# A change to a kernel

A Trainium2 kernel in Tile for eight cores. Each change is traced through the code before it is run; then its result is given, and at the end why.

## The inputs

From the reference program:

~~~python
D_MODEL = 1024
BATCH = 1
SEQ = 1024
DEPTH = 2
CHUNK = 64
HEAD_DIM = 64
A_Q_HEADS = 6
A_KV_HEADS = 2
A_GROUP = A_Q_HEADS // A_KV_HEADS
WINDOW = 128
A_PREV_CHUNKS = WINDOW // CHUNK - 1
A_BAND = (A_PREV_CHUNKS + 1) * CHUNK
B_HEADS = 6
B_QK_DIM = 32
B_V_DIM = 2 * B_QK_DIM
Q_BLOCK = 128
POOL_WINDOWS = (2, 4, 8, 16)
C_GROUPS = len(POOL_WINDOWS)
C_GROUP_DIM = 64
A_WIDTH = A_Q_HEADS * HEAD_DIM
B_WIDTH = B_HEADS * B_V_DIM
C_WIDTH = C_GROUPS * C_GROUP_DIM
MIX_WIDTH = A_WIDTH + B_WIDTH + C_WIDTH
IN_SPLITS = (A_Q_HEADS * HEAD_DIM, A_KV_HEADS * HEAD_DIM, A_KV_HEADS * HEAD_DIM,
             B_HEADS * 2 * B_QK_DIM, B_HEADS * 2 * B_QK_DIM, B_WIDTH, C_WIDTH)
IN_WIDTH = sum(IN_SPLITS)
IN_OFFSETS = tuple(int(v) for v in np.cumsum(IN_SPLITS)[:-1])
N_REL_BUCKETS = 32
REL_MAX_DISTANCE = 128
N_ATTN_HEADS = A_Q_HEADS + B_HEADS
D_FF = 2816
CONV_WIDTH = 3
LN_EPS = 1e-5
SUBLN_EPS = 1e-5
NEG_INF = -1e30
ALPHA = (2 * DEPTH) ** 0.25
def setup_float32(seed: int = 0) -> dict:
    key = jax.random.key(0)
    ks = jax.random.split(key, 24)
    f32 = jnp.float32
    nrm = lambda k, shape, sc: jax.random.normal(k, shape, f32) * sc
    return {
        'x': nrm(ks[0], (BATCH, SEQ, D_MODEL), 1.0),
        'w_in': nrm(ks[1], (DEPTH, D_MODEL, IN_WIDTH), D_MODEL ** -0.5),
        'a_sink': nrm(ks[2], (DEPTH, A_Q_HEADS), 0.5),
        'lam_q1': nrm(ks[3], (DEPTH, B_QK_DIM), 0.1),
        'lam_k1': nrm(ks[4], (DEPTH, B_QK_DIM), 0.1),
        'lam_q2': nrm(ks[5], (DEPTH, B_QK_DIM), 0.1),
        'lam_k2': nrm(ks[6], (DEPTH, B_QK_DIM), 0.1),
        'b_subln_g': 1.0 + nrm(ks[7], (DEPTH, B_V_DIM), 0.02),
        'c_pool_w': nrm(ks[8], (DEPTH, C_GROUPS, C_GROUP_DIM, C_GROUP_DIM), C_GROUP_DIM ** -0.5),
        'c_scale': 1.0 + nrm(ks[9], (DEPTH, C_WIDTH), 0.1),
        'w_o': nrm(ks[10], (DEPTH, MIX_WIDTH, D_MODEL), BETA * MIX_WIDTH ** -0.5),
        'ln1_g': 1.0 + nrm(ks[11], (DEPTH, D_MODEL), 0.02),
        'ln1_b': nrm(ks[12], (DEPTH, D_MODEL), 0.02),
        'w_up': nrm(ks[13], (DEPTH, D_MODEL, 2 * D_FF), D_MODEL ** -0.5),
        'conv_w': nrm(ks[14], (DEPTH, CONV_WIDTH, 2 * D_FF), CONV_WIDTH ** -0.5),
        'conv_b': nrm(ks[15], (DEPTH, 2 * D_FF), 0.02),
        'w_down': nrm(ks[16], (DEPTH, D_FF, D_MODEL), BETA * D_FF ** -0.5),
        'ln2_g': 1.0 + nrm(ks[17], (DEPTH, D_MODEL), 0.02),
        'ln2_b': nrm(ks[18], (DEPTH, D_MODEL), 0.02),
        'rel_bias': nrm(ks[19], (N_REL_BUCKETS, N_ATTN_HEADS), 0.5),
    }
def setup_float32(seed=0):
    import zlib
    import numpy as np
    out = dict(_drawn_inputs(seed))
    spreads = {}
    factors = {'a_sink': 8.0,
     'lam_q1': 8.0,
     'lam_k1': 3.223,
     'lam_q2': 3.785,
     'lam_k2': 3.257,
     'b_subln_g': 8.0,
     'conv_b': 6.463}
    for name, (base, spread) in spreads.items():
        noise = np.random.default_rng([zlib.crc32(name.encode()), seed]).standard_normal(out[name].shape)
        drawn = base * np.exp(spread * noise) if base else spread * noise
        out[name] = jnp.asarray(drawn.astype(out[name].dtype))
    for name, factor in factors.items():
        out[name] = (out[name] * factor).astype(out[name].dtype)
    return out
def setup_inputs():
    return {k: jnp.asarray(v).astype(jnp.bfloat16) for k, v in setup_float32(0).items()}
~~~

## The kernel

This version passes the check below.

~~~python
import math
from contextlib import ExitStack
import numpy as np
import concourse.bass as bass
from concourse import mybir
BF = mybir.dt.bfloat16
F32 = mybir.dt.float32
AF = mybir.ActivationFunctionType
ALU = mybir.AluOpType
AX = mybir.AxisListType
NP_BF = mybir.dt.np(BF) if hasattr(mybir.dt, "np") else None
ENG = {mybir.EngineType.PE, mybir.EngineType.Activation, mybir.EngineType.DVE, mybir.EngineType.Pool,
       mybir.EngineType.SP}
GROUP = [list(range(8))]
NEG = -1e30
ALPHA = 4.0 ** 0.25
FT = [(0, 128), (128, 128), (256, 96)]
def input_shard_spec():
    c = ("core_a", "core_b", "hbm")
    return {"x": (None, c, None), "w_down": (None, c, None)}
def _bucket(rel):
    n = np.abs(rel)
    large = 8 + (np.log(np.maximum(n, 1).astype(np.float32) / np.float32(8))
                 / np.float32(math.log(16)) * np.float32(8)).astype(np.int32)
    large = np.minimum(large, 15)
    return np.where(rel > 0, 16, 0) + np.where(n < 8, n, large)
def _consts():
    import ml_dtypes
    bf = ml_dtypes.bfloat16
    ident = np.eye(128, dtype=np.float32)
    anti = ident[::-1].copy()
    onehot = np.zeros((32, 384), np.float32)
    b = _bucket(np.arange(384) - 255)
    onehot[b, np.arange(384)] = 1.0
    qq = np.arange(128)[:, None]
    m = np.arange(256)[None, :]
    mask_b = np.where((qq < 64) & (m >= 192), NEG, 0.0)
    ok = np.where(qq < 64, (m >= 64) & (m < 192), m >= 128)
    mask_a = np.where(ok, 0.0, NEG)
    mask_a0 = np.where(ok & (m >= 128), 0.0, NEG)
    masks = np.concatenate([mask_b, mask_a0, mask_b, mask_a], 1).reshape(128, 2, 512)
    masks = np.ascontiguousarray(masks.transpose(1, 0, 2))
    cnt = np.zeros((2, 128, 2, 128), np.float32)
    for i in range(2):
        for tl in range(2):
            for g in range(2):
                w = (2, 4, 8, 16)[tl * 2 + g]
                t = np.arange(128) + 1 + i * 128
                cnt[i, g * 64:(g + 1) * 64, tl, :] = 1.0 / np.minimum(t, w)
    flag = np.zeros((2, 128, 1), np.float32)
    flag[1] = 1.0
    misc = np.concatenate([cnt.reshape(2, 128, 256), flag], 2)
    return (np.concatenate([ident, anti], 1).astype(bf), onehot.astype(bf), masks.astype(bf), misc)
def kernel(tc, ins, outs):
    nc = tc.nc
    c_id, c_oh, c_mask, c_misc = _consts()
    d_id = nc.inline_tensor(c_id, name="k_id")
    d_oh = nc.inline_tensor(c_oh, name="k_oh")
    d_mask = nc.inline_tensor(c_mask, name="k_mask")
    d_misc = nc.inline_tensor(c_misc, name="k_misc")
    pid = nc.partition_id()
    prev = (pid + 7) % 8
    notfirst = (pid + 7) // 8
    with (
        tc.sbuf_pool(name="const", bufs=1) as cp,
        tc.sbuf_pool(name="w", bufs=1) as wp,
        tc.sbuf_pool(name="act", bufs=1) as ap,
        tc.sbuf_pool(name="work", bufs=2) as wk,
        tc.sbuf_pool(name="small", bufs=4) as sm,
        tc.psum_pool(name="ps", bufs=1) as pp,
        tc.tile_pool(name="dram", bufs=1, space=bass.MemoryType.DRAM) as dp,
        tc.manual_schedule(engines=ENG),
    ):
        def bank(b, nb=1, dt=F32):
            n = 512 * nb * (1 if dt == F32 else 2)
            return pp.tile([128, n], dt, name=f"b{b}", tag=f"b{b}_{nb}_{dt}", offset=2048 * b)
        class Coll:
            def __init__(self, outs_, sems):
                self.st, self.outs, self.got = ExitStack(), outs_, set()
                self.cc = self.st.enter_context(tc.collective(replica_groups=GROUP, shared_outs=outs_, sems=sems))
            def send(self, i, src, **kw):
                self.cc.remote_dma_broadcast_einops(self.outs[i], src, remote_sem=self.cc.sems[i], **kw)
            def acquire(self, i):
                self.got.add(i)
                self.cc.wait_inc(self.cc.sems[i], 16, acquire=[self.outs[i]])
            def close(self):
                for i in range(len(self.outs)):
                    if i not in self.got:
                        self.acquire(i)
                self.st.close()
        def open_kv():
            halall = ap.tile([128, 8, 288], BF, name="halall")
            kvall = ap.tile([128, 2, 8, 384], BF, name="kvall", tag="xa")
            return halall, kvall, Coll([halall[:], kvall[:, 0], kvall[:, 1]], 3)
        kvs = open_kv()
        oh = cp.tile([32, 384], BF, name="oh")
        nc.scalar.dma_start(out=oh[:], in_=d_oh[:, :])
        rb = cp.tile([32, 12], BF, name="rb")
        nc.scalar.dma_start(out=rb[:], in_=ins["rel_bias"][:, :])
        ids = cp.tile([128, 256], BF, name="ids")
        nc.scalar.dma_start(out=ids[:], in_=d_id[:, :])
        ident, anti = ids[:, 0:128], ids[:, 128:256]
        x_sb = ap.tile([128, 1024], BF, name="x_sb", tag="mixT")
        nc.sync.dma_start(out=x_sb[:], in_=ins["x"][0])
        WG = ((384, 640), (1792, 2048), (1024, 1792), (0, 384), (640, 1024))
        def load_win(l, groups=WG, w=None):
            if w is None:
                w = wp.tile([128, 8, 2048], BF, name="w_in", tag="w_in")
            src = ins["w_in"][l].rearrange("(k p) n -> p k n", p=128)
            for a, b in groups:
                nc.sync.dma_start(out=w[:, :, a:b], in_=src[:, :, a:b])
            return w
        w_in = {0: load_win(0, WG[:2])}
        mask = cp.tile([128, 512], BF, name="mask")
        sq_ = nc.gpsimd
        rb15 = cp.tile([128, 12], BF, name="rb15")
        warmj = cp.tile([128, 512], BF, name="junk")
        nc.vector.memset(warmj[:].bitcast(F32), 0.0)
        sq_.dma_start(out=rb15[:], in_=ins["rel_bias"][15:16, :].to_broadcast([128, 12]))
        nc.gpsimd.dma_start(out=mask[:], in_=d_mask[bass.ds(notfirst, 1), :, :].rearrange("o p f -> p (o f)"))
        misc = cp.tile([128, 257], F32, name="misc")
        nc.gpsimd.dma_start(out=misc[:], in_=d_misc[bass.ds(notfirst, 1), :, :].rearrange("o p f -> p (o f)"))
        sink = cp.tile([128, 2, 6], BF, name="sink")
        sq_.dma_start(out=sink[:], in_=ins["a_sink"][:, :].unsqueeze(0).to_broadcast([128, 2, 6]))
        lams = cp.tile([128, 4, 2, 32], BF, name="lams")
        rows = cp.tile([70, 128], BF, name="rows")
        cvr = cp.tile([8, 704], BF, name="cvr")
        wbd = cp.tile([128, 2, 2, 128], BF, name="wbd")
        nc.vector.memset(wbd[:].rearrange("p a b c -> p (a b c)").bitcast(F32), 0.0)
        def load_lams():
            for i, n in enumerate(("lam_q1", "lam_k1", "lam_q2", "lam_k2")):
                sq_.dma_start(out=lams[:, i], in_=ins[n][:, :].unsqueeze(0).to_broadcast([128, 2, 32]))
        def load_rows():
            for i in range(2):
                sq_.dma_start(out=wbd[64 * i:64 * i + 64, :, :, 64 * i:64 * i + 64].rearrange("p l t d -> p (l t) d"),
                              in_=ins["c_pool_w"][:, :, :, :].rearrange("l (t g) c d -> g c (l t) d", g=2)[i])
            sq_.dma_start(out=rows[64:68, :], in_=ins["c_scale"][:, :].rearrange("l (k p) -> (l k) p", p=128))
            sq_.dma_start(out=rows[68:70, 0:64], in_=ins["b_subln_g"][:, :])
            sq_.dma_start(out=rows[68:70, 64:128], in_=ins["b_subln_g"][:, :])
            for i, n in enumerate(("ln1_g", "ln1_b", "ln2_g", "ln2_b")):
                sq_.dma_start(out=rows[16 * i:16 * i + 16, :], in_=ins[n][:, :].rearrange("l (k p) -> (l k) p", p=128))
        gB = cp.tile([128, 1024], BF, name="gB")
        bB = cp.tile([128, 1024], BF, name="bB")
        def load_late():
            for gu in range(2):
                off = pid * 352 + 2816 * gu
                nc.sync.dma_start(out=cvr[0:6, 352 * gu:352 * gu + 352],
                                  in_=ins["conv_w"][:, :, :].rearrange("l i n -> (l i) n")[:, bass.ds(off, 352)])
                nc.sync.dma_start(out=cvr[6:8, 352 * gu:352 * gu + 352], in_=ins["conv_b"][:, bass.ds(off, 352)])
            nc.sync.dma_start(out=gB[:], in_=ins["ln2_g"][1:2, :].to_broadcast([128, 1024]))
            nc.sync.dma_start(out=bB[:], in_=ins["ln2_b"][1:2, :].to_broadcast([128, 1024]))
        def gate(dst, after):
            nc.gpsimd.tensor_copy(dst, after)
        def load_wo(l, after):
            wo = wp.tile([128, 8, 1024], BF, name="w_o", tag="w_o")
            gate(wo[:, 0, 0:1], after)
            nc.sync.dma_start(out=wo[:], in_=ins["w_o"][l].rearrange("(k p) n -> p k n", p=128))
            return wo
        def load_wu(l):
            wu = wp.tile([128, 8, 704], BF, name="w_up", tag="w_up")
            src = ins["w_up"][l].rearrange("(k p) n -> p k n", p=128)
            for gu in range(2):
                nc.sync.dma_start(out=wu[:, :, 352 * gu:352 * gu + 352],
                                  in_=src[:, :, bass.ds(pid * 352 + 2816 * gu, 352)])
            return wu
        def load_wd(l, after):
            wd = wp.tile([128, 3, 1024], BF, name="w_dn", tag="w_dn")
            gate(wd[:, 0, 0:1], after)
            nc.sync.dma_start(out=wd[:, 0:2, :], in_=ins["w_down"][l, 0:256, :].rearrange("(k p) n -> p k n", p=128))
            nc.sync.dma_start(out=wd[0:96, 2, :], in_=ins["w_down"][l, 256:352, :])
            return wd
        w_o, w_u, w_d = {}, {}, {}
        mhalf = cp.tile([128, 8], F32, name="mhalf")
        nc.vector.memset(mhalf[:], -0.5)
        junk = warmj
        mone = cp.tile([128, 1], F32, name="mone")
        nc.vector.memset(mone[:], -1.0)
        tiny = cp.tile([128, 2], F32, name="tiny")
        nc.vector.memset(tiny[:], 0.0)
        qbp = cp.tile([128, 12, 128], BF, name="qbp")
        nc.vector.memset(qbp[:].rearrange("p a b -> p (a b)").bitcast(F32), 0.0)
        akx = cp.tile([128, 2, 2, 192], BF, name="akx")
        nc.vector.memset(akx[:].rearrange("p a b c -> p (a b c)").bitcast(F32), 0.0)
        def warm(n, b=7):
            p = bank(b)
            for _ in range(n):
                nc.tensor.matmul(p[:], junk[:, 0:128], junk[:], start=True, stop=True)
        def table(f):
            nc.scalar.activation(tiny[:, 1:2], tiny[:, 0:1], f)
        def transpose_in(src, evac, b0):
            for j in range(4):
                p = bank(b0 + j, 1, BF)
                for k in (2 * j, 2 * j + 1):
                    nc.tensor.transpose(p[:, (k - 2 * j) * 128:(k - 2 * j + 1) * 128], src[k // 4][:, k % 4 * 128:(k % 4 + 1) * 128], ident)
                evac(p, j)
        table(AF.Exp)
        warm(5)
        p = bank(6)
        nc.tensor.matmul(p[0:12, 0:384], rb[:], oh[:], start=True, stop=True)
        lsb = cp.tile([12, 384], BF, name="lsb")
        nc.vector.tensor_copy(lsb[:], p[0:12, 0:384])
        ldr = dp.tile([12, 384], BF, name="ldr")
        nc.sync.dma_start(out=ldr[:], in_=lsb[:])
        load_win(0, WG[2:3], w_in[0])
        near = ap.tile([128, 12, 256], BF, name="near", tag="actT")
        lap = ldr[:]
        def load_near(h0):
            nc.sync.dma_start(out=near[:, h0:h0 + 6], in_=bass.AP(lap.tensor, lap.offset + h0 * 384, [[1, 128], [384, 6], [1, 256]]))
        load_near(0)
        load_near(6)
        load_win(0, WG[3:], w_in[0])
        xT = ap.tile([128, 8, 128], BF, name="xT", tag="xT", bufs=2)
        def ev0(p, j):
            dst = xT[:, 2 * j:2 * j + 2, :].rearrange("p k s -> p (k s)")
            (nc.scalar.copy if j % 2 else nc.vector.tensor_copy)(dst, p[:, 0:256])
        transpose_in((x_sb[:, 0:512], x_sb[:, 512:1024]), ev0, 0)
        warm(6)
        biasA = cp.tile([128, 6, 256], BF, name="biasA")
        biasB = cp.tile([128, 6, 1024], BF, name="biasB")
        fulls = [ap.tile([128, 4, 1920], BF, name="full", tag="xb"), wp.tile([128, 2, 1920], BF, name="full2", tag="w_o")]
        neg2 = float(np.array([NEG, NEG], dtype=c_id.dtype).view(np.float32)[0])
        for f, (h0, nh) in zip(fulls, ((0, 4), (4, 2))):
            for h in range(nh):
                nc.gpsimd.memset(f[:, h, 1024:1920].bitcast(F32), neg2)
            src = rb15[:, 6 + h0:6 + h0 + nh].unsqueeze(2).to_broadcast([128, nh, 768])
            if h0:
                nc.vector.tensor_copy(f[:, :, 0:768], src)
            else:
                nc.scalar.copy(f[:, :, 0:768], src)
        def bias_a():
            for g in range(3):
                p = bank((4, 5, 7)[g])
                nc.tensor.matmul(p[:], anti, near[:, 2 * g:2 * g + 2, :], start=True, stop=True)
                nc.vector.tensor_tensor(out=biasA[:, 2 * g:2 * g + 2, :], in0=p[:].rearrange("p (a b) -> p a b", a=2),
                                        in1=mask[:, 256:512].unsqueeze(1).to_broadcast([128, 2, 256]), op=ALU.add)
        def bias_b():
            for g in range(3):
                full = fulls[g // 2][:, 2 * (g % 2):2 * (g % 2) + 2, :]
                p = bank((4, 5, 7)[g])
                nc.tensor.matmul(p[:], anti, near[:, 6 + 2 * g:8 + 2 * g, :], start=True, stop=True)
                nc.vector.tensor_tensor(out=full[:, :, 768:1024], in0=p[:].rearrange("p (a b) -> p a b", a=2),
                                        in1=mask[:, 0:256].unsqueeze(1).to_broadcast([128, 2, 256]), op=ALU.add)
                cpy = (nc.vector.tensor_copy, nc.scalar.copy, nc.vector.tensor_copy)[g]
                cpy(biasB[:, 2 * g:2 * g + 2, :], full[:, :, bass.ds((7 - pid) * 128, 1024)])
        vec = cp.tile([128, 70], F32, name="vec")
        lam_init = [0.8 - 0.6 * math.exp(-0.3 * l) for l in range(2)]
        def vec_params():
            p = bank(7, 1, BF)
            nc.tensor.transpose(p[:, 0:70], rows[:, :], ident[0:70, 0:70])
            nc.vector.tensor_copy(vec[:], p[:, 0:70])
            nc.vector.tensor_scalar_mul(vec[:, 64:68], vec[:, 64:68], 1.0 / ALPHA)
            for l in range(2):
                nc.vector.tensor_scalar_mul(vec[:, 68 + l:69 + l], vec[:, 68 + l:69 + l],
                                            8.0 * (1.0 - lam_init[l]) / ALPHA)
        cv = cp.tile([128, 2, 3, 8], F32, name="cv")
        def conv_params():
            p = bank(6, 1, BF)
            for gu in range(2):
                for t, (o, n) in enumerate(FT):
                    i = gu * 3 + t
                    nc.tensor.transpose(p[0:n, i * 8:i * 8 + 8], cvr[:, 352 * gu + o:352 * gu + o + n], ident[0:8, 0:8])
            pv = p[:, 0:48].rearrange("p (g t c) -> p g t c", g=2, t=3)
            nc.vector.tensor_copy(cv[:, :, 0:2, :], pv[:, :, 0:2, :])
            nc.vector.tensor_copy(cv[0:96, :, 2, :], pv[0:96, :, 2, :])
        lt = cp.tile([128, 2, 2, 32], F32, name="lt")
        ls = cp.tile([128, 2, 2], F32, name="ls")
        neglam = cp.tile([128, 2], F32, name="neglam")
        def lam_params():
            for i in range(2):
                nc.vector.tensor_tensor(out=lt[:, i], in0=lams[:, 2 * i], in1=lams[:, 2 * i + 1], op=ALU.mult)
            nc.vector.tensor_reduce(out=ls[:], in_=lt[:], axis=AX.X, op=ALU.add)
            nc.scalar.activation(ls[:], ls[:], AF.Exp)
            nc.vector.tensor_tensor(out=neglam[:], in0=ls[:, 1], in1=ls[:, 0], op=ALU.subtract)
            for l in range(2):
                nc.vector.tensor_scalar_add(neglam[:, l:l + 1], neglam[:, l:l + 1], -lam_init[l])
        def layer_norm(z):
            st = sm.tile([128, 2, 6], F32, name="st")
            mv = sm.tile([128, 2], F32, name="mv")
            rs = sm.tile([128, 2], F32, name="rsd")
            for h in range(2):
                nc.vector.bn_stats(out=st[:, h, :], in_=z[h][:])
            nc.vector.bn_aggr(out=mv[:], in_=st[:].rearrange("p a b -> p (a b)"))
            nc.vector.tensor_scalar_add(rs[:, 0:1], mv[:, 1:2], 1e-5 / ALPHA ** 2)
            nc.gpsimd.tensor_tensor(out=rs[:, 0:1], in0=rs[:, 0:1], in1=mhalf[:, 0:1], op=ALU.pow)
            nc.vector.scalar_tensor_tensor(out=rs[:, 1:2], in0=mv[:, 0:1], scalar=-1.0, in1=rs[:, 0:1],
                                           op0=ALU.mult, op1=ALU.mult)
            return mv, rs
        def normed(z, rs, dt):
            n = [wk.tile([128, 512], dt, name=f"nrm{h}", tag=f"nrm{h}", bufs=1) for h in range(2)]
            nc.scalar.activation(n[0][:], z[0][:], AF.Identity, bias=rs[:, 1:2], scale=rs[:, 0:1])
            nc.vector.tensor_scalar(n[1][:], z[1][:], rs[:, 0:1], rs[:, 1:2], op0=ALU.mult, op1=ALU.add)
            return n
        def ln_T(z, gcol, bcol, warmup):
            mv, rs = layer_norm(z)
            warm(warmup)
            n = normed(z, rs, BF)
            xt = ap.tile([128, 8, 128], BF, name="xT", tag="xT", bufs=2)
            def ev(p, j):
                for k in (2 * j, 2 * j + 1):
                    src = p[:, (k - 2 * j) * 128:(k - 2 * j + 1) * 128]
                    g, b = vec[:, gcol + k:gcol + k + 1], vec[:, bcol + k:bcol + k + 1]
                    if j % 2:
                        nc.vector.tensor_scalar(xt[:, k, :], src, g, b, op0=ALU.mult, op1=ALU.add)
                    else:
                        nc.scalar.activation(xt[:, k, :], src, AF.Identity, bias=b, scale=g)
            transpose_in(n, ev, 2)
            return xt
        def residual(z, xt):
            for k in range(8):
                nc.tensor.matmul(z[k // 4][:, k % 4 * 128:(k % 4 + 1) * 128], xt[:, k, :], ident, start=(k % 4 == 0), stop=False,
                                 skip_group_check=True)
        for l in range(2):
            w = w_in[l]
            HK, HV, HC = 0, 128, 256
            KT, VB = 0, 384
            hal = ap.tile([128, 288], BF, name="hal")
            kv = ap.tile([128, 768], BF, name="kv")
            def projT(dst, cols):
                for k in range(8):
                    nc.tensor.matmul(dst, cols(k), xT[:, k, :], start=(k == 0), stop=(k == 7))
            def projR(dst, a, b):
                for k in range(8):
                    nc.tensor.matmul(dst, xT[:, k, :], w[:, k, a:b], start=(k == 0), stop=(k == 7))
            p = bank(6)
            projT(p[:, 0:128], lambda k: w[:, k, 384:512])
            projR(p[:, 128:256], 512, 640)
            nc.vector.tensor_copy(hal[:, HK:HK + 256], p[:, 0:256])
            cx = wk.tile([128, 2, 144], F32, name="cx")
            p = bank(7)
            for j in range(2):
                projT(p[:, j * 128:(j + 1) * 128], lambda k: w[:, k, 1792 + 128 * j:1920 + 128 * j])
            pv = p[:, 0:256].rearrange("p (t s) -> p t s", t=2)
            nc.vector.tensor_copy(hal[:, HC:HC + 32].rearrange("p (t s) -> p t s", t=2), pv[:, :, 112:128])
            nc.scalar.copy(cx[:, :, 16:144], pv)
            halall, kvall, cc = kvs
            cc.send(0, hal[:], repeat="R p f -> S p R f")
            for g in range(2):
                for e in range(2):
                    nc.gpsimd.tensor_copy(akx[64 * e:64 * e + 64, g, e, 64:192], hal[64 * g:64 * g + 64, HK:HK + 128])
            vpx = ap.tile([128, 128], BF, name="vpx")
            nc.gpsimd.memset(vpx[0:64, :], 0.0)
            if l == 0:
                warm(9, 3)
            p = bank(0)
            for j in range(3):
                projT(p[:, j * 128:(j + 1) * 128], lambda k: w[:, k, 1024 + 128 * j:1152 + 128 * j])
            nc.vector.tensor_copy(kv[:, KT:KT + 384], p[:, 0:384])
            cc.send(1, kv[:, KT:KT + 384], repeat="R p f -> S p R f")
            if l == 1:
                cc.acquire(0)
            def v_proj():
                p = bank(1)
                projR(p[:, 0:384], 1408, 1792)
                nc.scalar.copy(kv[:, VB:VB + 384], p[:, 0:384])
                cc.send(2, kv[:, VB:VB + 384], repeat="R p f -> S p R f")
                cc.close()
            if l == 0:
                v_proj()
                load_lams()
                bias_a()
            hk = ap.tile([128, 64], BF, name="hk")
            nc.vector.tensor_copy(hk[:], halall[:, bass.ds(prev, 1), HK + 64:HK + 128].rearrange("p o f -> p (o f)"))
            for g in range(2):
                for e in range(2):
                    nc.vector.tensor_copy(akx[64 * e:64 * e + 64, g, e, 0:64], hk[64 * g:64 * g + 64, :])
            nc.vector.tensor_copy(vpx[64:128, :], halall[64:128, bass.ds(prev, 1), HV:HV + 128].rearrange("p o f -> p (o f)"))
            nc.vector.tensor_scalar_mul(
                cx[:, :, 0:16],
                halall[:, bass.ds(prev, 1), HC:HC + 32].rearrange("p o (t s) -> p (o t) s", t=2), misc[:, 256:257])
            nc.vector.tensor_copy(biasA[:, :, 0], sink[:, l, :])
            if l == 0:
                bias_b()
            qa = ap.tile([128, 3, 128], BF, name="qa")
            p = bank(2)
            for j in range(3):
                projT(p[:, j * 128:(j + 1) * 128], lambda k: w[:, k, 128 * j:128 * j + 128])
            nc.scalar.mul(qa[:].rearrange("p a b -> p (a b)"), p[:, 0:384], 0.125)
            mixT = ap.tile([128, 8, 128], BF, name="mixT", tag="mixT")
            s2 = wk.tile([128, 2, 144], F32, name="s2")
            s4 = wk.tile([128, 2, 144], F32, name="s4")
            eng = nc.gpsimd
            eng.tensor_add(s2[:, :, 1:144], cx[:, :, 1:144], cx[:, :, 0:143])
            eng.tensor_add(s4[:, :, 3:144], s2[:, :, 3:144], s2[:, :, 1:142])
            s8 = wk.tile([128, 144], F32, name="s8")
            s16 = wk.tile([128, 144], F32, name="s16")
            eng.tensor_add(s8[:, 7:144], s4[:, 1, 7:144], s4[:, 1, 3:140])
            eng.tensor_add(s16[:, 15:144], s8[:, 15:144], s8[:, 7:136])
            mean = wk.tile([128, 2, 128], F32, name="mean")
            mi = misc[:, 0:256].rearrange("p (t s) -> p t s", t=2)
            eng.tensor_mul(mean[0:64, 0, :], s2[0:64, 0, 16:144], mi[0:64, 0, :])
            eng.tensor_mul(mean[64:128, 0, :], s4[64:128, 0, 16:144], mi[64:128, 0, :])
            eng.tensor_mul(mean[0:64, 1, :], s8[0:64, 16:144], mi[0:64, 1, :])
            eng.tensor_mul(mean[64:128, 1, :], s16[64:128, 16:144], mi[64:128, 1, :])
            yc = wk.tile([128, 2, 128], BF, name="yc")
            eng.tensor_sub(yc[:], mean[:], cx[:, :, 16:144])
            nmA = sm.tile([128, 6], F32, name="nmA")
            sA = sm.tile([128, 6], F32, name="sA")
            pA = ap.tile([128, 6, 256], BF, name="pA")
            for g in range(2):
                s = bank(4 + 2 * g, 2)
                for j in range(3):
                    h = 3 * g + j
                    o = s[:, j * 256:(j + 1) * 256]
                    nc.tensor.matmul(o, ident, biasA[:, h, :], start=True, stop=False, skip_group_check=True)
                    nc.tensor.matmul(o[:, 64:256], qa[:, h // 2, :], akx[:, g, h % 2, :],
                                     start=False, stop=True, skip_group_check=True)
                sv = s[:, 0:768].rearrange("p (j m) -> p j m", j=3)
                nc.vector.tensor_reduce(out=nmA[:, 3 * g:3 * g + 3], in_=sv, axis=AX.X, op=ALU.max, negate=True)
                for j in range(3):
                    h = 3 * g + j
                    nc.scalar.activation(pA[:, h, :], sv[:, j, :], AF.Exp, bias=nmA[:, h:h + 1],
                                         accum_out=sA[:, h:h + 1])
            p = bank(3)
            for j in range(3):
                projT(p[:, j * 128:(j + 1) * 128], lambda k: w[:, k, 640 + 128 * j:768 + 128 * j])
            qn = ap.tile([128, 3, 128], BF, name="qn")
            nc.vector.tensor_scalar_mul(qn[:].rearrange("p a b -> p (a b)"), p[:, 0:384], 32.0 ** -0.5)
            for b in range(4):
                e = nc.vector if b < 2 else nc.gpsimd
                e.tensor_copy(qbp[32 * b:32 * b + 32].rearrange("p (j b) s -> p j b s", b=4)[:, :, b, :],
                              qn[32 * b:32 * b + 32])
            if l == 1:
                v_proj()
            if l == 0:
                load_rows()
            if l == 0:
                w_o[0] = load_wo(0, kvall[:, 1, 0, 0:1])
                w_u[0] = load_wu(0)
                w_d[0] = load_wd(0, kvall[:, 1, 0, 0:1])
                load_late()
                w_in[1] = load_win(1)
            else:
                w_d[1] = load_wd(1, kvall[:, 1, 0, 0:1])
            nmB = sm.tile([128, 12], F32, name="nmB")
            sB = sm.tile([128, 12], F32, name="sB")
            rB = sm.tile([128, 6], F32, name="rB")
            cB = sm.tile([128, 6], F32, name="cB")
            sl = sm.tile([128, 6], F32, name="sl")
            ep = sm.tile([128, 6], F32, name="ep")
            ss = sm.tile([128, 6], F32, name="ss")
            S, E, W, D = {}, {}, {}, {}
            def qk(i):
                S[i] = bank(2 * (i % 2), 2)
                for hf in range(2):
                    nc.tensor.matmul(S[i][:, hf * 512:(hf + 1) * 512], qbp[:, i, :],
                                     kvall[:, 0, 4 * hf:4 * hf + 4, i // 4 * 128:(i // 4 + 1) * 128],
                                     start=True, stop=True)
            def score(i):
                sb_ = wk.tile([128, 1024], F32, name="sb_", tag="hc", bufs=3)
                nc.vector.tensor_tensor_reduce(out=sb_[:], in0=S[i][:], in1=biasB[:, i // 2, :], scale=-1.0, scalar=3.0e38,
                                               op0=ALU.add, op1=ALU.min, accum_out=nmB[:, i:i + 1])
                S[i] = sb_
            def expo(i):
                E[i] = wk.tile([128, 1024], BF, name=f"e{i % 2}", tag=f"ho{i % 2}")
                nc.scalar.activation(E[i][:], S[i][:], AF.Exp, bias=nmB[:, i:i + 1], scale=-1.0,
                                     accum_out=sB[:, i:i + 1])
            def smalls(h):
                if h < 5:
                    nc.gpsimd.tensor_scalar_mul(sl[:, h:h + 1], sB[:, 2 * h:2 * h + 1], neglam[:, l:l + 1])
                e = nc.gpsimd if h < 5 else nc.vector
                if h < 5:
                    e.tensor_tensor(out=rB[:, h:h + 1], in0=sB[:, 2 * h + 1:2 * h + 2], in1=mone[:], op=ALU.pow)
                    e.tensor_tensor(out=cB[:, h:h + 1], in0=rB[:, h:h + 1], in1=sl[:, h:h + 1], op=ALU.mult)
                else:
                    e.reciprocal(rB[:, h:h + 1], sB[:, 2 * h + 1:2 * h + 2])
                    e.scalar_tensor_tensor(out=cB[:, h:h + 1], in0=sB[:, 2 * h:2 * h + 1], scalar=neglam[:, l:l + 1],
                                           in1=rB[:, h:h + 1], op0=ALU.mult, op1=ALU.mult)
                D[h] = wk.tile([128, 128], BF, name="dg")
                e.tensor_scalar_mul(D[h][:], ident, cB[:, h:h + 1])
                nc.gpsimd.tensor_tensor(out=ep[:, h:h + 1], in0=sB[:, 2 * h:2 * h + 1], in1=sB[:, 2 * h:2 * h + 1], op=ALU.mult)
                nc.gpsimd.tensor_scalar_mul(ep[:, h:h + 1], ep[:, h:h + 1], 64e-5)
            def combine(h):
                W[h] = [(bank((4 if h < 5 else 2) + i), wk.tile([128, 512], BF, name=f"ws{i}", tag=f"ws{i}", bufs=1)) for i in range(2)]
                for r in range(8):
                    o = W[h][r // 4][0][:, r % 4 * 128:(r % 4 + 1) * 128]
                    nc.tensor.matmul(o, E[2 * h][:, r * 128:(r + 1) * 128], ident, start=True, stop=False,
                                     skip_group_check=True)
                    nc.tensor.matmul(o, E[2 * h + 1][:, r * 128:(r + 1) * 128], D[h][:], start=False, stop=True,
                                     skip_group_check=True)
            def evac0(h):
                nc.scalar.copy(W[h][0][1][:], W[h][0][0][:])
            def evac1(h):
                nc.vector.tensor_copy(W[h][1][1][:], W[h][1][0][:])
            def pv_mm(h):
                for r in range(8):
                    nc.tensor.matmul(oB[:, h * 64:h * 64 + 64], W[h][r // 4][1][:, r % 4 * 128:(r % 4 + 1) * 128],
                                     kvall[:, 1, r, h * 64:h * 64 + 64], start=(r == 0), stop=(r == 7),
                                     skip_group_check=True)
            oBs = wk.tile([128, 384], BF, name="oBs")
            jk = wk.tile([128, 64], F32, name="jk")
            def square(h):
                nc.scalar.activation(jk[:], oB[:, h * 64:h * 64 + 64], AF.Square, accum_out=ss[:, h:h + 1])
            def rms_a(h):
                nc.gpsimd.tensor_tensor(out=ss[:, h:h + 1], in0=ss[:, h:h + 1], in1=ep[:, h:h + 1], op=ALU.add)
                nc.gpsimd.tensor_tensor(out=ss[:, h:h + 1], in0=ss[:, h:h + 1], in1=mhalf[:, 0:1], op=ALU.pow)
            def rms_b(j):
                nc.vector.tensor_tensor(out=oBs[:, 128 * j:128 * j + 128].rearrange("p (h d) -> p h d", h=2),
                                        in0=oB[:, 128 * j:128 * j + 128].rearrange("p (h d) -> p h d", h=2),
                                        in1=ss[:, 2 * j:2 * j + 2].unsqueeze(2).to_broadcast([128, 2, 64]), op=ALU.mult)
            def rms_c(j):
                p = bank(7, 1, BF)
                nc.tensor.transpose(p[:, 0:128], oBs[:, j * 128:(j + 1) * 128], ident)
                nc.scalar.activation(mixT[:, 3 + j, :], p[:, 0:128], AF.Copy, scale=vec[:, 68 + l:69 + l])
            def proj_o(ks):
                for h in range(2):
                    for k in ks:
                        nc.tensor.matmul(z[h][:], mixT[:, k, :], w_o[l][:, k, h * 512:(h + 1) * 512],
                                         start=False, stop=(k == 5), skip_group_check=True)
            rA = sm.tile([128, 6], F32, name="rA")
            oAs = wk.tile([128, 384], BF, name="oAs")
            pts = [bank(4 + g, 1, BF) for g in range(2)]
            ptS = [wk.tile([128, 768], BF, name=f"ptS{g}", tag=f"ptS{g}", bufs=1) for g in range(2)]
            def a_tr(g):
                for j in range(3):
                    for b in range(2):
                        nc.tensor.transpose(pts[g][:, (2 * j + b) * 128:(2 * j + b + 1) * 128],
                                            pA[:, 3 * g + j, b * 128:(b + 1) * 128], ident)
            def a_pv(g):
                for j in range(3):
                    h = 3 * g + j
                    nc.tensor.matmul(oA[:, h * 64:h * 64 + 64], ptS[g][:, 2 * j * 128:(2 * j + 1) * 128],
                                     vpx[:, g * 64:g * 64 + 64], start=True, stop=False, skip_group_check=True)
                    nc.tensor.matmul(oA[:, h * 64:h * 64 + 64], ptS[g][:, (2 * j + 1) * 128:(2 * j + 2) * 128],
                                     hal[:, HV + g * 64:HV + g * 64 + 64], start=False, stop=True, skip_group_check=True)
            a_tr(0)
            nc.vector.tensor_copy(ptS[0][:], pts[0][:, 0:768])
            qk(0)
            qk(1)
            a_tr(1)
            nc.scalar.copy(ptS[1][:], pts[1][:, 0:768])
            oA = bank(6)
            score(0)
            expo(0)
            a_pv(0)
            qk(2)
            a_pv(1)
            score(1)
            expo(1)
            nc.vector.reciprocal(rA[:], sA[:])
            nc.vector.tensor_tensor(out=oAs[:].rearrange("p (h d) -> p h d", h=6),
                                    in0=oA[:, 0:384].rearrange("p (h d) -> p h d", h=6),
                                    in1=rA[:].unsqueeze(2).to_broadcast([128, 6, 64]), op=ALU.mult)
            if l == 0:
                lam_params()
            smalls(0)
            qk(3)
            p = bank(7, 1, BF)
            for j in range(3):
                nc.tensor.transpose(p[:, j * 128:(j + 1) * 128], oAs[:, j * 128:(j + 1) * 128], ident)
            nc.scalar.mul(mixT[:, 0:3, :].rearrange("p a b -> p (a b)"), p[:, 0:384], 1.0 / ALPHA)
            def c_mix():
                p = bank(7)
                for t in range(2):
                    nc.tensor.matmul(p[:, t * 128:(t + 1) * 128], wbd[:, l, t, :], yc[:, t, :], start=True, stop=True)
                for t in range(2):
                    nc.scalar.activation(mixT[:, 6 + t, :], p[:, t * 128:(t + 1) * 128], AF.Copy,
                                         scale=vec[:, 64 + 2 * l + t:65 + 2 * l + t])
            oB = bank(6)
            for h in range(1, 6):
                score(2 * h)
                expo(2 * h)
                if h < 5:
                    qk(2 * h + 2)
                evac1(h - 2) if h >= 2 else None
                evac0(h - 2) if h >= 2 else None
                if h == 5:
                    z = [bank(0), bank(1)]
                    residual(z, xT)
                    proj_o((6, 7))
                if h >= 2:
                    pv_mm(h - 2)
                score(2 * h + 1)
                expo(2 * h + 1)
                if h == 4:
                    rms_b(0)
                    rms_c(0)
                if h == 3:
                    square(0)
                    square(1)
                    rms_a(0)
                    rms_a(1)
                if h == 3:
                    if l == 0:
                        vec_params()
                    c_mix()
                if h == 2:
                    xlb = ap.tile([128, 4, 8, 256], BF, name="xlb", tag="xb")
                    xl = [xlb[:, i] for i in range(4)]
                    xcc = Coll(xl, 4)
                combine(h - 1)
                if h < 5:
                    qk(2 * h + 3)
                if h == 5:
                    square(2)
                    square(3)
                    rms_a(2)
                    rms_a(3)
                smalls(h)
            proj_o((0,))
            combine(5)
            evac0(4)
            evac1(4)
            pv_mm(4)
            evac0(5)
            evac1(5)
            rms_b(1)
            square(4)
            rms_a(4)
            proj_o((1,))
            pv_mm(5)
            square(5)
            rms_a(5)
            rms_c(1)
            proj_o((2, 3, 4))
            rms_b(2)
            rms_c(2)
            proj_o((5,))
            table(AF.Silu)
            x1T = ln_T(z, 8 * l, 16 + 8 * l, 5)
            for i in range(4):
                xcc.send(i, x1T[:, 2 * i:2 * i + 2, :].rearrange("p k s -> p (k s)"), repeat="R p f -> S p R f")
            xcc.close()
            if l == 0:
                conv_params()
            warm(9)
            if l == 0:
                w_o[1] = load_wo(1, xl[3][:, 0, 0:1])
            wu, wd = w_u[l], w_d[l]
            actT = ap.tile([128, 3, 1024], BF, name="actT", tag="actT")
            PIECES = [(0, 512), (512, 256), (768, 256)]
            rbuf = ap.tile([128, 8192], BF, name="rbuf", tag="xa")
            rss = [rbuf[:, 8 * c0:8 * (c0 + cn)].rearrange("p (r f) -> p r f", r=8) for c0, cn in PIECES]
            ycc = Coll(rss, 3)
            tiles = [(t, gu) for t in range(3) for gu in range(2)]
            hb = {tg: (6, 0, 2, 4, 6, 0)[i] for i, tg in enumerate(tiles)}
            def up_mm(hp, t, gu, ks, hfs=(0, 1)):
                o, n = FT[t]
                for hf in hfs:
                    dst = hp[hf][0:n, :] if t == 2 else hp[0:n, hf * 512:(hf + 1) * 512]
                    for k in ks:
                        nc.tensor.matmul(dst, wu[:, k, 352 * gu + o:352 * gu + o + n],
                                         xl[k // 2][:, 4 * hf:4 * hf + 4, (k % 2) * 128:(k % 2 + 1) * 128],
                                         start=(k == 0), stop=(k == 7), skip_group_check=True)
            hps, sgs, hcs, hos = {}, {}, {}, {}
            def stt(out, in0, c, in1):
                nc.vector.scalar_tensor_tensor(out=out, in0=in0, scalar=c, in1=in1, op0=ALU.mult, op1=ALU.add)
            def coef(t, gu):
                n = FT[t][1]
                return [cv[0:n, gu, t, 3 * l + i:3 * l + i + 1] for i in range(3)] + [cv[0:n, gu, t, 6 + l:7 + l]]
            def tap2(t, gu, h=None):
                n, c, hp = FT[t][1], coef(t, gu), hps[(t, gu)]
                if (t, gu) not in hcs:
                    hcs[(t, gu)] = wk.tile([128, 1024], F32, name="hc", tag="hc", bufs=3)
                    hos[(t, gu)] = wk.tile([128, 1024], BF, name=f"ho{gu}", tag=f"ho{gu}")
                hc = hcs[(t, gu)]
                if h is None:
                    nc.scalar.activation(hc[0:n, :], hp[0:n, :], AF.Identity, bias=c[3], scale=c[2])
                else:
                    nc.scalar.activation(hc[0:n, 512 * h:512 * h + 512], hp[h][0:n, :], AF.Identity, bias=c[3], scale=c[2])
            def taps(t, gu, h=None):
                n, c, hp, hc, ho = FT[t][1], coef(t, gu), hps[(t, gu)], hcs[(t, gu)], hos[(t, gu)]
                if h is None:
                    stt(hc[0:n, 1:1024], hp[0:n, 0:1023], c[1], hc[0:n, 1:1024])
                    stt(ho[0:n, 2:1024], hp[0:n, 0:1022], c[0], hc[0:n, 2:1024])
                elif h == 0:
                    stt(hc[0:n, 1:512], hp[0][0:n, 0:511], c[1], hc[0:n, 1:512])
                    stt(ho[0:n, 2:512], hp[0][0:n, 0:510], c[0], hc[0:n, 2:512])
                else:
                    p, q = hp[1], hp[0]
                    stt(hc[0:n, 512:513], q[0:n, 511:512], c[1], hc[0:n, 512:513])
                    stt(hc[0:n, 513:1024], p[0:n, 0:511], c[1], hc[0:n, 513:1024])
                    stt(ho[0:n, 512:514], q[0:n, 510:512], c[0], hc[0:n, 512:514])
                    stt(ho[0:n, 514:1024], p[0:n, 0:510], c[0], hc[0:n, 514:1024])
                if not h:
                    nc.gpsimd.tensor_copy(ho[0:n, 0:2], hc[0:n, 0:2])
            def silu(t):
                n = FT[t][1]
                sgs[t] = wk.tile([128, 1024], BF, name="sg", tag="sg")
                nc.scalar.activation(sgs[t][0:n, :], hos[(t, 0)][0:n, :], AF.Silu)
            def gate_mul(t, a=0, b=1024):
                n = FT[t][1]
                nc.vector.tensor_tensor(out=actT[0:n, t, a:b], in0=sgs[t][0:n, a:b], in1=hos[(t, 1)][0:n, a:b], op=ALU.mult)
            for tg in tiles[:2]:
                hps[tg] = bank(hb[tg], 2)
            for q in range(4):
                for tg in tiles[:2]:
                    up_mm(hps[tg], *tg, (2 * q, 2 * q + 1))
            for tg in tiles[2:]:
                hps[tg] = [bank(hb[tg]), bank(hb[tg] + 1)] if tg[0] == 2 else bank(hb[tg], 2)
                up_mm(hps[tg], *tg, range(8))
            tap2(0, 0)
            for t in range(2):
                tap2(t, 1)
                taps(t, 0)
                if t == 0:
                    tap2(1, 0)
                else:
                    tap2(2, 0, 0)
                silu(t)
                taps(t, 1)
                gate_mul(t)
            taps(2, 0, 0)
            tap2(2, 0, 1)
            taps(2, 0, 1)
            tap2(2, 1, 0)
            tap2(2, 1, 1)
            silu(2)
            taps(2, 1, 0)
            taps(2, 1, 1)
            gate_mul(2, 0, 512)
            gate_mul(2, 512, 1024)
            table(AF.Exp)
            if l == 0:
                w_u[1] = load_wu(1)
            sbuf = ap.tile([128, 8192], BF, name="sbuf", tag="xb")
            def down_mm(q0, y, per, c0, cn, ts):
                for r in range(q0, q0 + per):
                    o = (r - q0) * cn
                    for t in ts:
                        n = FT[t][1]
                        nc.tensor.matmul(y[o // 512][:, o % 512:o % 512 + cn], actT[0:n, t, r * 128:(r + 1) * 128],
                                         wd[0:n, t, c0:c0 + cn], start=(t == 0), stop=(t == 2), skip_group_check=True)
            yb = 2
            for pi, (c0, cn) in enumerate(PIECES):
                snd = sbuf[:, 8 * c0:8 * (c0 + cn)].rearrange("p (r f) -> p r f", r=8)
                per = 1024 // cn
                ys = []
                for r0_ in range(0, 8, per):
                    ys.append((r0_, (bank(yb), bank(yb + 1))))
                    yb = (yb + 2) % 8
                    if pi == 0 and r0_ < 3 * per:
                        down_mm(*ys[-1], per, c0, cn, (0, 1))
                        if r0_ < 2 * per:
                            continue
                    else:
                        down_mm(*ys[-1], per, c0, cn, (0, 1, 2))
                    for q0, y in ys:
                        if pi == 0 and q0 < 3 * per:
                            down_mm(q0, y, per, c0, cn, (2,))
                        dst = snd[:, q0:q0 + per, :].rearrange("p r f -> p (r f)")
                        nc.vector.tensor_scalar_mul(dst[:, 0:512], y[0][:], 1.0 / ALPHA)
                        nc.scalar.mul(dst[:, 512:1024], y[1][:], 1.0 / ALPHA)
                    ys = []
                ycc.send(pi, snd, rearrange="R P S F -> S P R F")
            ycc.close()
            z = [bank(0), bank(1)]
            residual(z, x1T)
            for pi, (c0, cn) in enumerate(PIECES):
                for r in range(8):
                    nc.tensor.matmul(z[c0 // 512][:, c0 % 512:c0 % 512 + cn], ident, rss[pi][:, r, :], start=False, stop=(r == 7),
                                     skip_group_check=True)
            if l == 0:
                kvs = open_kv()
                xT = ln_T(z, 32 + 8 * l, 48 + 8 * l, 6)
            else:
                yall = ap.tile([128, 8, 1024], BF, name="yall", tag="xb")
                fcc = Coll([yall[:]], 1)
                mv, rsd = layer_norm(z)
                n = normed(z, rsd, F32)
                yo = ap.tile([128, 1024], BF, name="yo")
                for h, e in ((0, nc.gpsimd), (1, nc.vector)):
                    hs = slice(h * 512, (h + 1) * 512)
                    e.tensor_tensor(out=n[h][:], in0=n[h][:], in1=gB[:, hs], op=ALU.mult)
                    e.tensor_tensor(out=yo[:, hs], in0=n[h][:], in1=bB[:, hs], op=ALU.add)
                fcc.send(0, yo[:], repeat="R p f -> S p R f")
                fcc.close()
                nc.sync.dma_start(out=outs[0][0].rearrange("(r p) d -> p r d", p=128), in_=yall[:])
~~~

## The check

Each version is built for the chip and then run in the instruction-level simulator with its race detector on. The run must end, and the outputs must be finite and agree with the reference within bounds. A version can fail by a data race, a semaphore race, a deadlock, NaN or inf, wrong values, a read of memory that it has not written, or a refusal by the build. The simulator fills memory that was never written with NaN and refuses most reads of bytes that still belong to an earlier tile. Tile gives a tile its slot at its first write; tiles of one tag take their slots in the order in which the code first writes them, while other ready work may be reordered; a deadlock over slots is found when the kernel is built. The race detector takes semaphore waits and drains, with what follows from them, as order. Queue order serves between TensorE's matmuls and transposes, except in the row-tile case below; on another engine it does not order a compute instruction's write after an earlier compute instruction's read, whatever the distance. It also counts as data races, when nothing orders them, two engines on one PSUM bank and 32-partition quadrant, reads included; two matmuls from different row tiles of one tiling mode into one bank and quadrant; and two Pool instructions in which different Q7 cores both read or both write the same 16 partitions, the cores being counted from each operand's start partition. A wait on an engine's compute instruction covers its earlier compute instructions. Most reads of SBUF or PSUM bytes last written under another tensor's name are refused, padding included.

## Change 1, to the kernel above

~~~diff
--- before.py
+++ after.py
@@ -3,6 +3,8 @@
 import numpy as np
 import concourse.bass as bass
 from concourse import mybir
+from concourse.kernels.custom_comms.operand import DstId, remote_transfer
+from concourse.libnrt import PhysicalAddress, get_dma_mask_from_physical, logical_to_physical_core_id
 BF = mybir.dt.bfloat16
 F32 = mybir.dt.float32
 AF = mybir.ActivationFunctionType
@@ -755,13 +757,35 @@
             else:
                 yall = ap.tile([128, 8, 1024], BF, name="yall", tag="xb")
                 fcc = Coll([yall[:]], 1)
-                mv, rsd = layer_norm(z)
-                n = normed(z, rsd, F32)
+                st = sm.tile([128, 2, 6], F32, name="st")
+                mv = sm.tile([128, 2], F32, name="mv")
+                rs = sm.tile([128, 1], F32, name="rsf")
+                for h in range(2):
+                    nc.vector.bn_stats(out=st[:, h, :], in_=z[h][:])
+                nc.vector.bn_aggr(out=mv[:], in_=st[:].rearrange("p a b -> p (a b)"))
+                nc.vector.tensor_scalar_add(rs[:], mv[:, 1:2], 1e-5 / ALPHA ** 2)
+                nc.gpsimd.tensor_tensor(out=rs[:], in0=rs[:], in1=mhalf[:, 0:1], op=ALU.pow)
                 yo = ap.tile([128, 1024], BF, name="yo")
-                for h, e in ((0, nc.gpsimd), (1, nc.vector)):
-                    hs = slice(h * 512, (h + 1) * 512)
-                    e.tensor_tensor(out=n[h][:], in0=n[h][:], in1=gB[:, hs], op=ALU.mult)
-                    e.tensor_tensor(out=yo[:, hs], in0=n[h][:], in1=bB[:, hs], op=ALU.add)
-                fcc.send(0, yo[:], repeat="R p f -> S p R f")
+                n = [wk.tile([128, 512], F32, name=f"nrm{h}", tag=f"nrm{h}", bufs=1) for h in range(2)]
+                for h in range(2):
+                    nc.vector.scalar_tensor_tensor(out=n[h][:], in0=z[h][:], scalar=mv[:, 0:1],
+                                                   in1=gB[:, h * 512:(h + 1) * 512], op0=ALU.subtract, op1=ALU.mult)
+                for h in range(2):
+                    nc.vector.scalar_tensor_tensor(out=yo[:, h * 512:(h + 1) * 512], in0=n[h][:], scalar=rs[:, 0:1],
+                                                   in1=bB[:, h * 512:(h + 1) * 512], op0=ALU.mult, op1=ALU.add)
+                def phys(arm, rank):
+                    return logical_to_physical_core_id(arm.logical - arm.logical % 8 + rank, arm.node_id_4, trn_type="TRN2")
+                for arm in tc.SwitchCoreId([mybir.EngineType.Pool]):
+                    r, dst = arm.logical % 8, phys(arm, 0)
+                    pa = PhysicalAddress.from_phys(dst)
+                    fcc.cc.remote_dma_fused([remote_transfer(
+                        dst_ids=[DstId(rid=pa.rid, pnc=pa.pnc)],
+                        dma_engine_mask=get_dma_mask_from_physical(arm.pa.phys, dst),
+                        remote_sem=fcc.cc.sems[0].sem, src=yo[:], dst=yall[:, r, :])])
+                    if r == 0:
+                        fcc.cc.wait_inc(fcc.cc.sems[0], sum(bin(get_dma_mask_from_physical(phys(arm, q), dst)).count("1")
+                                                            for q in range(8)), acquire=[yall[:]])
+                fcc.got.add(0)
                 fcc.close()
-                nc.sync.dma_start(out=outs[0][0].rearrange("(r p) d -> p r d", p=128), in_=yall[:])
+                with tc.If(pid == 0):
+                    nc.sync.dma_start(out=outs[0][0].rearrange("(r p) d -> p r d", p=128), in_=yall[:])
~~~

### Trace

1. The hunks, in order.
   - Imports: `DstId`, `remote_transfer`, `PhysicalAddress`, `get_dma_mask_from_physical` and `logical_to_physical_core_id` are added. No buffer is touched.
   - Final norm, in the `l == 1` branch: the calls to `layer_norm` and `normed` are replaced by inline code. It touches `st`, `mv`, a new `rs` of [128,1] F32 with name `rsf` in `sm`, `mhalf`, the `nrm0`/`nrm1` tiles, `yo`, `gB`, `bB`, and PSUM banks 0 and 1 through `z`.
   - Send: the broadcast of `yo` into every core's `yall` becomes one `remote_dma_fused` per core, aimed at rank 0, inside `tc.SwitchCoreId` on Pool. It touches `yall[:, r, :]` and `fcc.cc.sems[0]`.
   - Wait: `wait_inc(..., 16, acquire=...)` on every core becomes a computed wait on rank 0 alone; `fcc.got.add(0)` makes `close` skip its own wait.
   - Output: the DMA to `outs[0]` is put under `tc.If(pid == 0)`.

2. Arithmetic of the norm. The old form was `n = z*rs + (-mean*rs)`, then `n*g + b`. The new form is `n = (z - mean)*g`, then `yo = n*rs + b`. With `op0=ALU.subtract`, `in0=z[h]` and `scalar=mv[:, 0:1]`, the first operation is z minus the mean. The two forms agree algebraically. `rs` is `(var + 1e-5/ALPHA**2) ** -0.5`, by `tensor_scalar_add` and then the same Pool `pow` with `mhalf[:, 0:1]`. The intermediate stays F32 and `yo` is bf16 as before. Values close.

3. Operand legality. The first `scalar_tensor_tensor` takes one PSUM tensor (`z[h]`), one SBUF tensor (`gB`, bf16) and one SBUF pointer scalar (`mv`, F32). The Trainium skill's PSUM page allows a VectorE instruction at most one PSUM tensor input, pointer scalars not counted, so this is legal. The second reads `n[h]` and `bB`, both in SBUF and both starting at partition 0; the VectorE page's hang needs different start quadrants, so it does not apply. `pow` on Pool reads `rs` and `mhalf`, both in SBUF. Shapes are [128,512] throughout. Closed.

4. Who writes the operands? `gB` and `bB` are loaded in `load_late` during `l == 0`. `mhalf` is set at the start. `st` has both halves written by the `h` loop before `bn_aggr`. `rs` is written by VectorE, rewritten by Pool and read by VectorE; the two crossings are tile dependencies that Tile turns into waits. `yo` is written in halves 0:512 and 512:1024, so its 1024 columns are whole before the send. No unwritten read.

5. Bank neighbours. `z` is banks 0 and 1. The last TensorE write is the `rss` loop, ending with `stop=(r == 7)`. ScalarE previously read `z[0]` in `normed`; now VectorE alone reads both banks. No `warm` is issued in this branch, so bank 7 stays quiet too. The removed ScalarE access lowers the number of engines on bank 0, and the remaining read follows the matmuls by data dependency. Closed.

6. Slots. `nrm0` and `nrm1` have `bufs=1`. Earlier users were the bf16 tiles from `ln_T` at l = 0 (twice) and l = 1 (once), each long consumed by transposes. Here `n[0]` and `n[1]` are allocated once each and read once each by the `yo` instruction, so no later allocation waits on them. The old F32 use under the same tags fixed the slot size already. The new `rsf` tag costs four small slots in `sm`, which is negligible growth. Closed.

7. Source and destination of the fused transfer, by rank. Rank 0: `r = 0`, `dst = phys(arm, 0)`, writes its own `yall[:, 0, :]`. Rank 3: writes `yall[:, 3, :]` on rank 0. Rank 7: writes `yall[:, 7, :]`. Each destination is [128,1024] bf16, the shape of `yo`. Eight disjoint slices cover 8*1024 columns. The output rearrange `(r p) d -> p r d` puts slice r at rows 128r to 128r+127, the same order as the broadcast's `R` index. Closed on indices.

8. Is rank 0's `yall` free before a peer writes it? `yall` shares tag `xb` with `sbuf`, whose readers are the `ycc.send` transfers. `fcc = Coll([yall[:]], 1)` still comes before the norm and declares `yall` as `shared_outs`, and it is entered on every core. The peer-ready exchange that served the broadcast is attached to that context, and the new transfer is issued through the same `fcc.cc`. How `remote_dma_fused` consumes the ready signal is not printed. What is printed keeps the same context and the same buffer, so no disorder appears.

9. Semaphore count. The old wait was 16 for eight senders. The new sender q raises `sems[0]` on rank 0 once for each engine in `get_dma_mask_from_physical(phys(q), phys(0))`, if each engine posts one increment, as the DMA page describes for completion. The waiter sums `bin(mask).count("1")` over q = 0..7 with the same function and the same `dst`. For q = 0 the sender's mask uses `arm.pa.phys` with `dst`, and the sum's term uses `phys(arm, 0)`. For q = 3 the pair is rank 3's own physical id and `phys(arm, 3)`, which differs only if `arm.pa.phys` disagrees with `logical_to_physical_core_id`; nothing printed suggests that. If the masks have two bits each, the total is 16, the old constant. The wait needs every increment, so no subset can satisfy it early. Ranks 1 to 7 receive none and wait for none. No stale count, no shortfall.

10. Can a core hang? Rank 0's wait stands after its own send in its arm, so the send to itself is already issued. Ranks 1 to 7 send unconditionally in their arms. No core waits on rank 0's completion in the printed lines. `got.add(0)` stops `close` from issuing a 16-wait on ranks that receive nothing; without that line seven cores would hang. This closes the deadlock question.

11. Is the output DMA ordered after the arrivals? On rank 0 the Pool wait acquires `yall[:]`, and the SP DMA reads `yall[:]` afterwards, so Tile has a write-like access to depend on. The wait lies inside a Pool-only arm, and the DMA inside a `tc.If` block, which the language schedules as a unit. On ranks 1 to 7 the acquire is absent, but the branch `pid == 0` is not taken, so the unfilled `yall` is never read there. No NaN read arises from `yall`.

12. Who supplies the output on ranks 1 to 7? Before, every core wrote all 1024 rows to its `outs[0]`. Now only core 0 does. If the comparison takes every core's copy, seven copies hold unwritten NaN; if it takes core 0's, the result is complete. `input_shard_spec` describes inputs only, and the printed lines contain no output specification. The deciding line is left out. The explicit `If` on core 0 shows dependence on the second reading, but does not prove it.

13. Weighing. Norm arithmetic, bank access, slots, indices and counts close. The riskiest new access is the SP read of `yall` on rank 0, closed by `wait_inc(... acquire=[yall[:]])` with a sum over all eight senders. What stays open is the per-core output of step 12, which would show as NaN, and the unprinted handling of ready signals. The forecast is that the version passes, with unwritten output on the other cores as the main alternative.

Verdict before the run: it passes the check (chance of passing: 66 in 100).

### Result

The version passed the check.

## Why change 1 passed

A near version read memory that it had not written, or went out of bounds:

~~~text
concourse.bass_interp.WorkerFailure: Worker process crashed during simulation: 2 (exit code 1), 3 (exit code 1), 4 (exit code 1), 5 (exit code 1), 6 (exit code 1), 7 (exit code 1), 8 (exit code 1)
Worker 2 raised RuntimeError: Attempt to read data for sbuf tensor yall_2337 (id: 250) accessed memory that's potentially conflicting with
- sbuf_2192 (line 717, id: 249)
(The other workers' errors are in this exception's `raised`, and on stderr.)
~~~

From that version to this one:

~~~diff
--- before.py
+++ after.py
@@ -788,3 +788,4 @@
                 fcc.got.add(0)
                 fcc.close()
-                nc.sync.dma_start(out=outs[0][0].rearrange("(r p) d -> p r d", p=128), in_=yall[:])
+                with tc.If(pid == 0):
+                    nc.sync.dma_start(out=outs[0][0].rearrange("(r p) d -> p r d", p=128), in_=yall[:])
~~~

On cores other than 0, `yall` is never written: every `remote_transfer` has `dst=yall[:, r, :]` at the physical id from `phys(arm, 0)`. Its bytes there still belong to `sbuf`, which shares tag `xb`. The rule, from the check's text and the message, is that such a read is refused.

The near version ran the output DMA unconditionally. Workers 2 to 8 failed, and worker 2's message names `yall_2337` against `sbuf_2192`; worker 1, likely core 0, is not listed. The only differing line, `with tc.If(pid == 0):`, confines the read to the core whose eight slices are filled.

On core 0 the order comes from `acquire=[yall[:]]`. By default `wait_inc` executes nothing; it makes later accesses to `yall` wait for the announced count. The DMA after the switch join waits for the largest count over the arms, the sum of mask bits for all eight senders. `fcc.got.add(0)` stops `close` from announcing 16 more, which would never arrive on any core, core 0 included, and which the kernel's end would wait for.

Before the change each core received all eight broadcasts, so the unconditional read was sound. A chip run of this version was not run.

The trace in hindsight. The forecast was right. Step 11 decided it: the other cores do not take the branch, so "the unfilled `yall` is never read there". Step 10 is false in "Rank 0's wait stands after its own send in its arm", offered as what avoids a hang: `wait_inc` by default only declares a count and holds no engine, so its place after the send is not what avoids a hang. Its "seven cores would hang" is short by one: the extra 16 would be announced on core 0 too, where the eight sends are already counted. Step 11 also writes "The wait lies inside a Pool-only arm"; only the declaration does, and the output DMA is what waits. Steps 8, 9 and 12 leaned on unprinted facts: the ready signals, the mask bits, and whose output is compared. The pass settles all three for the simulator, including that output written by core 0 alone is accepted.

To carry over. When a broadcast becomes a gather to one core, check that every later read of the receive buffer is confined to that core, since on the others the slot still holds the earlier tile of its tag.
